# A change to a kernel

A Trainium2 kernel in raw Bass. Each change is traced through the code before it is run; then its result is given, and at the end why.

## The inputs

From the reference program:

~~~python
D_MODEL = 1024
BATCH = 1
SEQ = 512
DEPTH = 2
N_A = DEPTH // 2
N_B = DEPTH - N_A
N_HEADS = 16
HEAD_DIM = D_MODEL // N_HEADS
CONV_W = 31
FFN_DIM = 2816
FFN_CONV_W = 3
PLE_DIM = 256
Q_BLOCK = 128
LN_EPS = 1e-5
DN_ALPHA = (2.0 * DEPTH) ** 0.25
DN_BETA = (8.0 * DEPTH) ** -0.25
DEPTH_2 = 1
HEAD_DIM_2 = 64
ROPE_DIM = HEAD_DIM_2 // 4
ROPE_THETA = 500000.0
DIFF_HEADS = 4
DIFF_V_DIM = 2 * HEAD_DIM_2
NSA_HEADS = 8
NSA_KV_HEADS = 2
NSA_GROUP = NSA_HEADS // NSA_KV_HEADS
N_BRANCH = 3
CMP_BLOCK = 32
CMP_STRIDE = 16
CMP_HIDDEN = 4 * HEAD_DIM_2
SEL_BLOCK = 64
SEL_TOP_N = 16
WINDOW = 512
D_FF = 2816
SEL_Q_CHUNK = 64
MIX_WIDTH = DIFF_HEADS * DIFF_V_DIM + NSA_HEADS * HEAD_DIM_2
IN_SIZES = (DIFF_HEADS * 2 * HEAD_DIM_2, DIFF_HEADS * 2 * HEAD_DIM_2, DIFF_HEADS * DIFF_V_DIM,
            NSA_HEADS * HEAD_DIM_2) + (NSA_KV_HEADS * HEAD_DIM_2,) * 6 + (NSA_HEADS * N_BRANCH,)
IN_WIDTH = sum(IN_SIZES)
EPS = 1e-6
NEG_INF = -1e30
FORCE_SCORE = 1e9
def setup_inputs(seed=0):
    out = dict(first_inputs(seed))
    for name, value in second_inputs(seed + 1).items():
        if name != "x":
            out[name + "_2"] = value
    return out
def setup_inputs(seed=0):
    import zlib
    import numpy as np
    out = dict(_drawn_inputs(seed))
    spreads = {}
    factors = {'a_pw1_b': 4.302,
     'a_ln_g': 4.801,
     'a_ln_b': 4.452,
     'ffn_conv_b': 6.452,
     'lambda_k2_2': 40.875,
     'cmp_pe_k_2': 25.554,
     'a_pw2_b': 3.458}
    for name, (base, spread) in spreads.items():
        noise = np.random.default_rng([zlib.crc32(name.encode()), seed]).standard_normal(out[name].shape)
        drawn = base * np.exp(spread * noise) if base else spread * noise
        out[name] = jnp.asarray(drawn.astype(out[name].dtype))
    for name, factor in factors.items():
        out[name] = (out[name] * factor).astype(out[name].dtype)
    return out
~~~

## The kernel

This version passes the check below. Parts that the changes do not touch are left out, as marked.

~~~python
from contextlib import ExitStack
import concourse.bass as bass
from concourse import mybir
F32 = mybir.dt.float32
F32R = mybir.dt.float32r
BF16 = mybir.dt.bfloat16
ACT = mybir.ActivationFunctionType
ALU = mybir.AluOpType
AX_X = mybir.AxisListType.X
P = 128
S = 512
D = 1024
KT = D // P
LAST = KT - 1
F = 2816
FT = F // P
# ... lines 17 to 45 left out
SLOTS = 4
TAIL = 2
PAD = 2 * P
LEAD = SLOTS - 1
# ... lines 50 to 63 left out
CHUNK = {}
NCHUNKS = 0
for _n, _k in COUNTS:
    CHUNK[_n] = NCHUNKS
# ... lines 68 to 81 left out
ROWS = ["pw2_b", "mix_g0", "mix_b0", "ffn_g0", "ffn_b0", "mix_g1", "mix_b1", "ffn_g1", "ffn_b1", "ff1_post", "mix_post",
# ... lines 83 to 98 left out
NITEMS = len(ITEMS)
# ... lines 100 to 116 left out
PARTS = [(3,), (2, 0), (1,)]
# ... lines 118 to 122 left out
SEVEN_FROM = (2, 2, 4, 4)
SEVENS = [(FT - n) // 2 for n in SEVEN_FROM]
PAIRED = (1, 1, 2, 2)
QH = KT // 2
MIX_S1, MIX_S2, MIX_S3 = 1, 0, 2
def build_block(nc, ws, xT, xN, pT, params, consts, rope, w1, rows, out):
    with ExitStack() as ctx:
        def sb(name, shape, dt=F32):
            return ctx.enter_context(nc.sbuf_tensor(name, shape, dt))
        def sem(name):
            return ctx.enter_context(nc.semaphore(name))
# ... lines 134 to 136 left out
        raw, = overlay([("raw", [P, SLOTS, 1024], F32)])
        wL = sb("wL", [P, SLOTS, 1024], F32R)
# ... lines 139 to 204 left out
        def pc(name, n=0, w=1):
            return par[:, bass.ds(PCOL[name] + n, w)]
# ... lines 207 to 211 left out
        raw_loaded = [sem(f"raw_loaded{j}") for j in range(SLOTS)]
        high_ready = sem("high_ready")
        low_ready = sem("low_ready")
        chunk_done = sem("chunk_done")
# ... lines 216 to 226 left out
        log_ready = sem("log_ready")
        rstd_ready = sem("rstd_ready")
        normed = sem("normed")
# ... lines 230 to 236 stand in the diff
        pre_sum = sem("pre_sum")
        stat_step = sem("stat_step")
        post_std = sem("post_std")
# ... lines 240 to 269 left out
        h_made = sem("h_made")
        h_high = sem("h_high")
        h_ready = sem("h_ready")
# ... lines 273 to 278 stand in the diff
        product_done = sem("product_done")
        first_kept = sem("first_kept")
        seven_sum = sem("seven_sum")
# ... lines 282 to 349 left out
        def rope_parts(i):
            name, h = ITEMS[i][1:]
            ring = cosine[:, ROPES.index(i) % 2, :]
# ... lines 353 to 376 left out
        def seven_at(inst, t):
            return sum(a * b for a, b in zip(SEVENS[:inst], PAIRED)) + t
        def plain_gates(inst):
            return sum(SEVEN_FROM[:inst]) + sum(a for a, b in zip(SEVENS[:inst], PAIRED) if b == 1)
        def seven_lows(inst):
# ... lines 382 to 387 stand in the diff
            if n < 2:
                return tmpR[:, 4 + 2 * n, :], tmpR[:, 5 + 2 * n, :], tmp[:, 5 + 2 * n, :]
            return rowR[:, 0, :], rowR[:, 1, :], b_row[:, S:D]
        def half_bank(b):
            return ps[b][:, 0:S // 2]
        def x_quarter(t, kh, th):
# ... lines 394 to 399 stand in the diff
        @block.sync
        def _(sp_e):
            sp_e.dma_start(raw[:, 0, :], ws[0]).then_inc(raw_loaded[0], 16)
            for k in range(KT):
                sp_e.dma_start(tmp[:, k, :], xT[k * P:k * P + P, :]).then_inc(x_loaded[k], 16)
                if k == FIRST_TILES - 1:
                    sp_e.dma_start(raw[:, 1, :], ws[1]).then_inc(raw_loaded[1], 16)
            sp_e.dma_start(raw[:, 2, :], ws[2]).then_inc(raw_loaded[2], 16)
            sp_e.dma_start(con[:], consts).then_inc(in_loaded, 16)
            sp_e.dma_start(par[:], params).then_inc(in_loaded, 16)
            sp_e.dma_start(raw[:, 3, :], ws[3]).then_inc(raw_loaded[3], 16)
            def load(t, j):
                c = t * SLOTS + j
                sp_e.wait_ge(chunk_done, c - SLOTS + 1)
                sp_e.dma_start(raw[:, j, :], ws[bass.ds(c, 1)].rearrange("o p n -> (o p) n"))\
                    .then_inc(raw_loaded[j], 16)
            def shift(n):
                j = n % 2
                if n >= 2:
                    sp_e.wait_ge(conv_done, n - 1)
                sp_e.wait_ge(glu_banks_free, n + 3)
                for c in range(LANES):
                    g = gpad[GROUP * c:GROUP * c + GROUP, j, 0:WIDE]
                    windows = bass.AP(g.tensor, g.offset, [g.ap[0], (1, LANES), g.ap[1]])
                    sp_e.dma_start(shifted[:, j, c, :], windows).then_inc(g_shifted[j], 16)
            for n in range(KT):
                c = SLOTS + 2 * n
                load(c // SLOTS, c % SLOTS)
                if n < LAST:
# ... lines 429 to 439 stand in the diff
            for half in range(2):
                w = slice(half * S, half * S + S)
                sp_e.wait_ge(block_taken, 8 * FULL["down3"] + 2 * (QT - 1) + half + 1)
                sp_e.dma_start(out[(QT - 1) * P:QT * P, w], xr[:, QT - 1, w]).then_inc(out_done, 16)
            sp_e.wait_ge(out_done, 16 * (QT + 1))
        @block.gpsimd
        def _(pool):
            def split(t, j):
                pool.wait_ge(high_ready, t * SLOTS + (j + 1))
                pool.tensor_tensor(wL[:, j, :], raw[:, j, :], fp(wH[:, j, :]), ALU.subtract).then_inc(low_ready, 1)
            def conv_part(n):
                j = n % 2
                pool.wait_ge(conv_free, n + 1)
                for i in range(1, pool_taps(n)):
# ... lines 454 to 459 left out
                    pool.tensor_tensor(pool_sum[:, j, :], first, prods[:, i, :], ALU.add).then_inc(pool_added, 1)
            def splits(lo, hi):
                up, down = -(-lo // SLOTS) * SLOTS, hi // SLOTS * SLOTS
                for c in range(lo, up):
                    split(c // SLOTS, c % SLOTS)
                with pool.Fori(up // SLOTS, down // SLOTS) as t:
                    for j in range(SLOTS):
                        split(t, j)
                for c in range(down, hi):
                    split(c // SLOTS, c % SLOTS)
            def low_of_last_sum(u, j, t):
# ... lines 471 to 483 stand in the diff
                    for i in (d0, d0 + 1):
                        split(i // SLOTS, i % SLOTS)
                    return d0 + 2
                with pool.Fori(0, SEVENS[inst]) as t:
                    for i in (c + 2, c + 3):
                        pool.wait_ge(high_ready, t * SLOTS + (i + 1))
                        pool.tensor_tensor(wL[:, i % SLOTS, :], raw[:, i % SLOTS, :], fp(wH[:, i % SLOTS, :]), ALU.subtract)\
                            .then_inc(low_ready, 1)
                return CHUNK[f"down{inst}"] + 2
# ... lines 493 to 501 left out
            lo, hi = hybrid0 + LEAD, hybrid0 + LEAD + NITEMS
            begun = 2 * KT + SLOTS
            for inst in range(3):
                splits(begun, CHUNK[f"gateup{inst}"] + 2 * SEVEN_FROM[inst] + (2 if PAIRED[inst] == 1 else 0))
                begun = plain_splits(inst)
            splits(begun, lo)
            for i in ROPES:
                whole, high, low = rope_parts(i)
                pool.wait_ge(rope_high, ROPES.index(i) + 1)
                pool.tensor_tensor(low, whole, fp(high), ALU.subtract).then_inc(rope_low, 1)
            pool.wait_ge(low_ready, hi)
            splits(hi, CHUNK["gateup3"] + 2 * SEVEN_FROM[3])
            splits(plain_splits(3), NCHUNKS)
        @block.tensor
        def _(pe):
# ... lines 517 to 521 left out
            def tile_product(bank, c, slot, rH=xH, rL=xL):
# ... lines 523 to 526 left out
                mm.then_inc(chunk_done, 1)
            def first_pair(b0, b1, c):
                def tile(i, b, k):
# ... lines 530 to 532 left out
                    if k == KT - 1:
                        mm.then_inc(chunk_done, 1)
# ... lines 535 to 567 left out
            def first_chunks(outs, c, name, xname, src, turn_at, fill):
# ... lines 569 to 575 left out
                for h in range(2):
                    for k in range(KT):
# ... lines 578 to 582 left out
                        for i, b in enumerate(outs):
                            mm = three(b[:, HALF[h]], ((c + i) % SLOTS, slice(k * P, k * P + P)), xH[:, k, HALF[h]],
                                       xL[:, k, HALF[h]], k == 0, k == KT - 1)
                            if h == 1 and k == KT - 1:
                                mm.then_inc(chunk_done, 1)
# ... lines 588 to 592 left out
            def full_product(name, nk, rH, rL, ready, banks_free, begun=()):
                c0 = CHUNK[name]
                def one_k(k):
# ... lines 596 to 603 left out
                    mm.then_inc(chunk_done, 1)
                def last_chunks():
                    pe.wait_ge(low_ready, c0 + nk)
                    ready(nk - 1)
                    for q in range(QT):
                        for k in range(nk - TAIL, nk):
# ... lines 610 to 613 left out
                            if q == QT - 1:
                                mm.then_inc(chunk_done, 1)
# ... lines 616 to 683 left out
            def paired_products(inst, t, j):
                u = seven_at(inst, j)
                s0, s1 = ((CHUNK[f"gateup{inst}"] + 2 * SEVEN_FROM[inst] + 2 * j + i) % SLOTS for i in range(2))
# ... lines 687 to 721 left out
            def seven_products(inst, t):
                u = seven_at(inst, 0)
                s0, s1 = ((CHUNK[f"gateup{inst}"] + 2 * SEVEN_FROM[inst] + 2 + i) % SLOTS for i in range(2))
# ... lines 725 to 762 left out
            def ffn(inst, xname):
# ... lines 764 to 781 left out
                cp = c0 + 2 * SEVEN_FROM[inst]
# ... lines 783 to 1151 left out
            for h in range(DIFF_HEADS):
# ... lines 1153 to 1155 left out
                pe.wait_ge(rope_low, ROPES.index(8 + 3 * h) + 1)
# ... lines 1157 to 1165 left out
            for i in range(DIFF_HEADS, MAPS + 1):
                j, branch = (i - DIFF_HEADS) // 2, (i - DIFF_HEADS) % 2
                ends = j and not branch
                if i < MAPS:
                    pe.wait_ge(rope_low, ROPES.index(19 + j) + 1)
# ... lines 1171 to 1195 left out
        def _(act):
            def load_p(layer):
                act.dma_start(pf[:], pT[layer].rearrange("(k p) t -> p k t", p=P)).then_inc(p_loaded, 16)
            def high(c, t=0):
                act.wait_ge(raw_loaded[c % SLOTS], t * 16 + 16 * (c // SLOTS + 1))
                act.activation(wH[:, c % SLOTS, :], raw[:, c % SLOTS, :], ACT.Copy).then_inc(high_ready, 1)
            def high_after(c, t=0):
                act.wait_ge(chunk_done, t * SLOTS + (c + 1))
# ... lines 1204 to 1226 left out
            def conf_norm():
# ... lines 1228 to 1243 left out
                for q in range(QT):
                    t = slice(q * P, q * P + P)
                    for b in range(2):
                        act.wait_ge(c_back, 2 * q + b + 1)
                        for n in range(4 * b, 4 * b + 4):
                            o = n % 4 * P
                            act.activation(tmp[:, n, t], ps[2 * q + b][:, o:o + P], ACT.Silu, scale=pc("aln_g", n),
                                           bias=pc("aln_b", n)).then_inc(affine, 1)
                            if n % 2:
# ... lines 1253 to 1259 stand in the diff
                               bias=cc("eps", 2)[:, eps:eps + 1]).then_inc(stat_step, 1)
                steps[0] += 1
                act.wait_ge(stat_step, steps[0])
                ins = act.activation(figure(name, q, to), figure(name, q, 9), ACT.Exp, scale=-0.5)
# ... lines 1264 to 1268 left out
            def deviation(name, q):
# ... lines 1270 to 1274 left out
                act.sem_inc(post_std, 1)
# ... lines 1276 to 1282 left out
            def post_block(name, q):
                if q < QT - 1:
                    act.wait_ge(block_done, (QT - 1) * FULL[name] + q + 1)
                else:
                    act.wait_ge(chunk_done, CHUNK[name] + dict(COUNTS)[name])
# ... lines 1288 to 1291 left out
                act.sem_inc(post_std, 1)
# ... lines 1293 to 1322 left out
            def mix_norm(layer):
                name, xname = ("pw2", "wo")[layer], f"mix{layer}"
                c0 = CHUNK[f"ple{layer}"]
                def keep(q):
                    if q < QT - 1:
                        act.wait_ge(proj_done, (QT - 1) * layer + q + 1)
                    else:
                        act.wait_ge(chunk_done, c0 + 2)
# ... lines 1331 to 1347 left out
            def ple(layer):
# ... lines 1349 to 1355 left out
                for b in range(8):
                    if b < 7:
                        act.wait_ge(gate_done, 7 * layer + b + 1)
                    else:
                        act.wait_ge(chunk_done, c0 + KT + 2)
# ... lines 1361 to 1370 left out
            def ffn(inst):
# ... lines 1372 to 1374 left out
                cp = c0 + 2 * base
# ... lines 1376 to 1391 left out
                for f in range(base):
                    if PAIRED[inst] == 1 or c0 + 2 * f + LEAD < cp:
                        high_after(c0 + 2 * f)
                    else:
                        act.wait_ge(chunk_done, c0 + 2 * f + 1)
# ... lines 1397 to 1403 left out
                def seven_highs(t):
                    high(cs, t)
                    act.wait_ge(w_mixed, t * 4 + (4 * u + 2))
                    high(cs + 1, t)
                    act.wait_ge(w_mixed, t * 4 + (4 * u + 3))
                    high_mixed(MIX_S2)
                    high_mixed(MIX_S1)
                    if inst < 2:
                        act.wait_ge(w_mixed, t * 4 + (4 * u + 4))
                        high_mixed(MIX_S3)
                    act.wait_ge(chunk_done, t * 4 + (cp + 1))
                    plain_gate(0, t * 2 + base, t, base)
                    if inst >= 2:
                        act.wait_ge(w_mixed, t * 4 + (4 * u + 4))
                        high_mixed(MIX_S3)
                def seven_gates(t, last=False):
                    high(cp + 4, t)
                    act.wait_ge(product_done, t * 5 + (5 * u + 1))
                    act.activation(tmp[:, 3, HALF[0]], half_bank(6), ACT.Copy).then_inc(first_kept, 1)
                    if last:
                        act.wait_ge(product_done, t * 5 + (5 * u + 2))
                        high_h(0)
                    high(cp + 5, t)
                    act.wait_ge(chunk_done, t * 4 + (cs + 1))
# ... lines 1428 to 1431 left out
                    if last:
# ... lines 1433 to 1440 left out
                        act.activation(tmp[:, 1, HALF[1]], tmp[:, 1, HALF[1]], ACT.Silu).then_inc(seven_gate, 1)
                def high_h(f):
# ... lines 1443 to 1455 stand in the diff
                    ba, g, kept = half_bank(seven_banks(j)[0]), tmp[:, j, :], tmp[:, 2 + j, HALF[0]]
                    act.wait_ge(product_done, t * 10 + (5 * (u + j) + 1))
                    act.activation(kept, ba, ACT.Copy).then_inc(first_kept, 1)
                    if last:
                        high(d0)
                        act.wait_ge(product_done, t * 10 + (5 * (u + j) + 2))
# ... lines 1462 to 1465 left out
                    act.wait_ge(chunk_done, t * 4 + (cp + 2 * j + 1))
                    act.activation(g[:, HALF[0]], ba, ACT.Silu).then_inc(seven_gate, 1)
                    if last:
# ... lines 1469 to 1471 left out
                if PAIRED[inst] == 2:
                    paired_highs(0, 0)
                    with act.Fori(0, count - 1) as t:
# ... lines 1475 to 1477 left out
                    paired_gates(count - 1, 1, last=True)
                else:
                    with act.Fori(0, count - 1) as t:
# ... lines 1481 to 1483 left out
                    seven_gates(count - 1, last=True)
                high(d0 + 2)
                act.wait_ge(product_done, 5 * seven_at(inst + 1, 0))
                high_h(4)
                act.wait_ge(chunk_done, d0)
# ... lines 1489 to 1538 left out
            def copy_qkv(p, j, which):
                act.wait_ge(chunk_done, CHUNK["qkv"] + 3 * p + which + 1)
# ... lines 1541 to 1548 left out
                act.sem_inc(q_free, 1)
            def copy_values(p, j):
# ... lines 1551 to 1553 left out
                act.sem_inc(q_free, 1)
# ... lines 1555 to 1585 left out
            act.sem_inc(q_free, 1)
# ... lines 1587 to 1597 left out
            load_row("mix_g1", g_row)
# ... lines 1599 to 1603 left out
            load_row("ffn_g1", g_row)
            load_row("ffn_b1", b_row[:])
# ... lines 1606 to 1616 left out
            pre_block("down1", "ff1_pre", 3)
            high_after(CHUNK["gateup2"] - 1)
            high_tiles("ff1_pre", 1, 0, 4, gain="ff1_pre")
# ... lines 1620 to 1626 stand in the diff
                post_block(name, 0)
                post_block(name, 1)
                pre_block(name, xname, 0)
# ... lines 1630 to 1638 left out
            halve_row("ff1_post")
            ffn(2)
            post_and_pre("down2", "mix_pre", "hybrid")
            act.wait_ge(chunk_done, CHUNK["down2"] + FT)
# ... lines 1643 to 1650 left out
            def copy_turned_item(i):
# ... lines 1652 to 1657 left out
                else:
# ... lines 1659 to 1661 left out
                    if name == "dv":
                        act.wait_ge(item_read[b], FINISHED[i])
                        act.sem_inc(dv_ready, 1)
            def high_part(i):
                whole, high_, low = rope_parts(i)
                act.wait_ge(roped, ROPES.index(i) + 1)
# ... lines 1668 to 1785 left out
        def _(dve):
# ... lines 1787 to 1844 left out
            def shift_block(xname, q):
                dve.wait_ge(x_normed, QT * TURN[xname] + q + 1)
                dve.tensor_tensor(xr[:, q, :], xg[:, q, :], b_row[:], ALU.add).then_inc(res_step, 1)
# ... lines 1848 to 1852 left out
            def update_block(name, q):
# ... lines 1854 to 1858 left out
                for half in range(2):
                    w = slice(half * S, half * S + S)
                    dve.wait_ge(gained, 8 * POST_OF[name] + 2 * q + half + 1)
                    dve.scalar_tensor_tensor(xr[:, q, w], ps[2 * q + half], figure(name, q, 4), xr[:, q, w], ALU.mult,
                                             ALU.add).then_inc(block_taken, 1)
# ... lines 1864 to 1891 left out
            def mix_x(to, a, b, op):
                dve.tensor_tensor(sumX[:, to, :, :], a, b, op).then_inc(x_mixed, 1)
# ... lines 1894 to 1951 left out
            def ffn(inst, xname):
                c0 = CHUNK[f"gateup{inst}"]
                base, count = SEVEN_FROM[inst], SEVENS[inst]
                cp = c0 + 2 * base
                cs = cp + 2
                s0, s1 = cs % SLOTS, (cs + 1) % SLOTS
                u = seven_at(inst, 0)
                dve.sem_inc(h_made, 2)
                def older_taps(to, src, f, t, at):
                    dve.wait_ge(tap2, t * 2 + (FT * inst + at + 1))
                    for tap in (1, 0):
                        back = FCONV_W - 1 - tap
                        dve.scalar_tensor_tensor(to[:, back:S], src[:, 0:S - back], pc(f"fcw{inst}", f * FCONV_W + tap),
                                                 to[:, back:S], ALU.mult, ALU.add).then_inc(tap10, 1)
                        if tap == 1:
                            dve.wait_ge(tap10, t * 4 + (2 * FT * inst + 2 * at + 1))
                def plain_first(f):
# ... lines 1969 to 1971 left out
                    dve.wait_ge(chunk_done, c0 + 2 * f + 2)
                    dve.tensor_tensor(whole_h(f), ps[5 + 2 * (f % 2)][:], tmp[:, f % 2, :], ALU.mult).then_inc(h_made, 1)
                def paired_sums(t, j):
                    c = cp + 2 * j
                    s0, s1 = c % SLOTS, (c + 1) % SLOTS
                    parts = [mixed_parts(j % 2, n) for n in range(3)]
# ... lines 1978 to 2009 stand in the diff
                    low_mixed(MIX_S1, 2)
                if inst >= 2:
# ... lines 2012 to 2025 left out
                def mix_weights(t):
                    for s, c in ((s0, cs), (s1, cs + 1)):
                        dve.wait_ge(raw_loaded[s], t * 16 + 16 * (c // SLOTS + 1))
                    a11, a12 = raw[:, s0, 0:S], raw[:, s0, S:2 * S]
                    a21, a22 = raw[:, s1, 0:S], raw[:, s1, S:2 * S]
                    sums = [sumW[:, n, 1, :] for n in range(3)]
                    dve.tensor_tensor(sums[MIX_S1], a11, a21, ALU.add).then_inc(w_mixed, 1)
                    dve.wait_ge(w_mixed, t * 4 + (4 * u + 1))
                    dve.tensor_tensor(a21, a21, a22, ALU.add).then_inc(w_mixed, 1)
                    dve.wait_ge(w_mixed, t * 4 + (4 * u + 2))
                    dve.tensor_tensor(sums[MIX_S2], a21, a11, ALU.add).then_inc(w_mixed, 1)
                    dve.wait_ge(w_mixed, t * 4 + (4 * u + 3))
                    dve.tensor_tensor(sums[MIX_S3], sums[MIX_S2], a12, ALU.add).then_inc(w_mixed, 1)
                    def low_slot(s, c):
                        dve.wait_ge(high_ready, t * 4 + (c + 1))
                        dve.tensor_tensor(wL[:, s, :], raw[:, s, :], fp(wH[:, s, :]), ALU.subtract).then_inc(seven_low, 1)
                    def low_mixed(n, made):
                        dve.wait_ge(w_mix_high, t * 3 + (3 * u + made))
                        dve.tensor_tensor(mixW[:, n, 1, :], sums[n], fp(mixW[:, n, 0, :]), ALU.subtract).then_inc(seven_low, 1)
                    dve.wait_ge(w_mixed, t * 4 + (4 * u + 4))
# ... lines 2046 to 2052 left out
                def plain_h(t):
                    dve.wait_ge(gate_act, t + (plain_gates(inst) + base + 1))
                    dve.wait_ge(chunk_done, t * 4 + (cp + 2))
                    dve.tensor_tensor(whole_h(t * 2 + base), ps[5][:], tmp[:, 0, :], ALU.mult).then_inc(h_made, 1)
                def seven_h(t, last=False):
# ... lines 2058 to 2062 left out
                    dve.wait_ge(product_done, t * 5 + (5 * u + 2))
                    dve.tensor_tensor(w, half_bank(7), kept, ALU.subtract).then_inc(seven_sum, 1)
                    dve.wait_ge(product_done, t * 5 + (5 * u + 3))
                    dve.wait_ge(seven_sum, t * 5 + (5 * u + 1))
                    dve.tensor_tensor(kept, w, half_bank(4), ALU.subtract).then_inc(seven_sum, 1)
                    dve.wait_ge(product_done, t * 5 + (5 * u + 4))
                    dve.wait_ge(seven_sum, t * 5 + (5 * u + 2))
                    dve.tensor_tensor(h[:, HALF[1]], half_bank(5), kept, ALU.add).then_inc(seven_sum, 1)
                    if last:
                        low_h(0)
                    dve.wait_ge(product_done, t * 5 + (5 * u + 5))
# ... lines 2074 to 2076 left out
                    dve.wait_ge(chunk_done, t * 4 + (cs + 2))
                    dve.tensor_tensor(h[:, HALF[0]], half_bank(5), w, ALU.add).then_inc(seven_sum, 1)
# ... lines 2079 to 2085 left out
                def paired_h(t, j, last=False):
                    h = whole_h(t * 2 + (base + j))
                    v = u + j
# ... lines 2089 to 2095 stand in the diff
                        dve.wait_ge(product_done, t * 10 + (5 * v + n))
# ... lines 2097 to 2109 stand in the diff
                    dve.tensor_tensor(h[:, HALF[1]], be, kept, ALU.add).then_inc(seven_sum, 1)
                    if last:
                        low_h(0)
                    else:
                        low_mixed(MIX_S2, 1)
                        low_slot(1)
                    produced(5)
                    dve.tensor_tensor(g[:, HALF[1]], bc, w, ALU.subtract).then_inc(seven_sum, 1)
                    if not last:
                        low_mixed(MIX_S1, 2)
                    dve.wait_ge(chunk_done, t * 4 + (cp + 2 * j + 2))
                    dve.tensor_tensor(h[:, HALF[0]], be, w, ALU.add).then_inc(seven_sum, 1)
# ... lines 2122 to 2124 left out
                if PAIRED[inst] == 2:
                    with dve.Fori(0, count - 1) as t:
# ... lines 2127 to 2129 left out
                    paired_h(count - 1, 1, last=True)
                else:
                    with dve.Fori(0, count - 1) as t:
# ... lines 2133 to 2137 left out
                    seven_h(count - 1, last=True)
# ... lines 2139 to 2141 left out
            dve.sem_inc(conv_free, 2)
            sums = (ps[6][:], ps[7][:])
            steps = dve_taps(0) + 2
            def finish_conv(n):
                dve.wait_ge(conv_done, n + 1)
                dve.wait_ge(taps, steps * n + dve_taps(n) + 2)
                dve.tensor_tensor(tmp[:, n, :], tmp[:, n, :], ps[4 + n % 2][:], ALU.add).then_inc(conv_free, 1)
                dve.wait_ge(conv_free, n + 3)
                dve.sem_inc(src_ready, 1)
            def gate(n):
                j = n % 2
                dve.wait_ge(glu_sig, n + 1)
                dve.wait_ge(chunk_done, 2 * n + 2)
# ... lines 2155 to 2158 left out
                dve.scalar_tensor_tensor(gpad[:, j, CONV_W - 1:], ps[2 * j + 1][:], pc("pw1_ba", n), sq[j],
                                         ALU.add, ALU.mult).then_inc(glu_banks_free, 1)
            for n in range(KT):
# ... lines 2162 to 2165 left out
                for i in range(dve_taps(n)):
# ... lines 2167 to 2174 left out
                    if i == 0:
                        ins = dve.tensor_scalar(sums[0], g, w, pc("dw_b", n), ALU.mult, ALU.add)
                    elif i == 1:
                        ins = dve.tensor_scalar(sums[1], g, w, None, ALU.mult)
                    else:
                        ins = dve.scalar_tensor_tensor(sums[i % 2], g, w, sums[i % 2], ALU.mult, ALU.add)
# ... lines 2181 to 2185 left out
                dve.tensor_tensor(tmp[:, n, :], sums[0], pool_sum[:, j, :], ALU.add).then_inc(taps, 1)
                dve.wait_ge(taps, steps * n + dve_taps(n) + 1)
                dve.tensor_tensor(tmp[:, n, :], sums[1], tmp[:, n, :], ALU.add).then_inc(taps, 1)
            finish_conv(KT - 1)
# ... lines 2190 to 2210 stand in the diff
                    centre_block("down0", q)
            low_tiles("ffn0", 0, 0, 2, shift="ffn_b0")
            centre_block("down0", 3)
            low_tiles("ffn0", 0, 2, 4, shift="ffn_b0")
            low_tiles("ffn0", 1, 0, 4, shift="ffn_b0")
            for q in range(QT):
                finish_block("down0", q)
            def scan(p, n, h, i, qt, o, w):
                dve.wait_ge(rest_ready, p * 6 + (2 * n + h + 1))
                left = ps[2 * n + h][:, o:o + w][:, ::-1]
                dve.tensor_tensor_scan(left, left, zero[:, 0:1].broadcast_to([P, w]), 1.0, ALU.mult, ALU.add)\
# ... lines 2222 to 2233 left out
            def pair(p, bank, more=True):
# ... lines 2235 to 2244 left out
                m = bass.ds(p, 1)
# ... lines 2246 to 2251 left out
            low_keys(0)
            with dve.Fori(0, KT - 1) as p:
                pair(p, value_bank(0))
# ... lines 2255 to 2271 stand in the diff
            finish_block("down1", 0)
            centre_block("down1", 1)
            finish_block("down1", 1)
# ... lines 2275 to 2296 left out
            dve.tensor_reduce(st[:, 128:130], st[:, 0:2 * DH].rearrange("p (a d) -> p a d", a=2), AX_X, ALU.add)\
                .then_inc(lam_steps, 1)
            hybrid0 = CHUNK["hybrid"]
            def take_item(i):
                kind, name, h = ITEMS[i]
                b = item_bank(i)
                dve.wait_ge(chunk_done, hybrid0 + i + 1)
# ... lines 2304 to 2316 left out
            def finish_copy(i):
                dve.wait_ge(chunk_done, hybrid0 + i + 1)
                b = item_bank(i)
                blk = (blk_k, blk_v)[i]
                for odd in range(2):
                    r = slice(DH * odd, DH * odd + DH)
                    for g in range(2):
                        src = ps[b][DH * g:DH * g + DH, :].rearrange("p (c s two) -> p s c two", s=8, two=2)
                        for half in range(2):
                            pe_ = par[r, PCOL[("pe_k", "pe_v")[i]] + 8 * half:][:, 0:8]\
                                .unsqueeze(2).broadcast_to([DH, 8, NC])
                            dve.tensor_tensor(blk[r, 8 * half:8 * half + 8, g, :], src[:, :, half:half + NC, odd], pe_,
                                              ALU.add).then_inc(item_read[b], 1)
                dve.wait_ge(item_read[b], FINISHED[i])
                dve.sem_inc(blocks_ready, 1)
            def finish_rope(i):
# ... lines 2333 to 2337 left out
                dve.tensor_tensor(rope_parts(i)[0], ps[b], cosine[:, r % 2, :], ALU.add).then_inc(item_read[b], 1)
                dve.wait_ge(item_read[b], FINISHED[i])
                dve.sem_inc(roped, 1)
# ... lines 2341 to 2376 left out
            def maxima(i):
                for t, qt in enumerate(TILES):
                    last = [part for part in PARTS if qt in part][0]
                    for m in range(2):
                        dve.wait_ge(s_ready[m], QT * i + max(SCORE_POS[i >= DIFF_HEADS][m].index(q)
# ... lines 2382 to 2384 left out
            def combine(h):
# ... lines 2386 to 2397 left out
                for t, qt in enumerate(TILES):
                    f = slice(PROB_COL[qt], PROB_COL[qt] + qt * P + P)
                    dve.wait_ge(scaled, QT * h + t + 1)
                    dve.scalar_tensor_tensor(prob[:, 0, f], prob[:, 0, f], st[:, 16 + 2 * t:17 + 2 * t], prob[:, 1, f],
                                             ALU.mult, ALU.add).then_inc(weights_ready, 1)
            def scale_weights(i):
                j, branch = (i - DIFF_HEADS) // 2, (i - DIFF_HEADS) % 2
                base = 2 * DIFF_HEADS + 3 * (i - DIFF_HEADS)
                for step, (lo, hi) in enumerate(((0, 2), (2, 6), (6, 8))):
                    dve.wait_ge(p_exp, 8 * i + hi)
                    dve.reciprocal(st[:, 16 + lo:16 + hi], st[:, 8 + lo:8 + hi]).then_inc(coef_ready, 1)
# ... lines 2409 to 2426 left out
            def compressed_maxima():
                dve.wait_ge(cmp_scored, 2)
                dve.wait_ge(pads_ready, 3)
                for g in range(2):
                    dve.tensor_tensor(pc_n[:, :, :, g, 0:NC],
                                      ps[6 + g].rearrange("p (q j c) -> p q j c", j=4, q=QT)[:, :, :, 0:NC],
                                      over_pairs("cadd"), ALU.add).then_inc(cmp_steps, 1)
# ... lines 2434 to 2438 left out
            def compressed_weights():
                dve.wait_ge(cmp_exp, 1)
                dve.tensor_reduce(st[:, 192:224], cmaps, AX_X, ALU.add).then_inc(cmp_sum, 1)
# ... lines 2442 to 2472 left out
            for i in range(DIFF_HEADS, MAPS + 1):
# ... lines 2474 to 2489 left out
                if ends:
                    n = 2 * j - 2
                    dve.wait_ge(x_high, XV["mixer"] + n + 1)
                    dve.scalar_tensor_tensor(xL[:, n, :], ps[sum_bank(j)], pc("subln"), fp(xH[:, n, :]), ALU.mult,
                                             ALU.subtract).then_inc(x_ready, 1)
# ... lines 2495 to 2501 stand in the diff
            update_block("wout", 3)
            low_tiles("ff2_pre", 0, 2, 4, gain="ff2_pre")
# ... lines 2504 to 2508 left out
def lay_out(inputs):
# ... lines 2510 to 2516 left out
    def mixed(*ws):
        return np.stack([by_output(w) for w in ws], axis=1).reshape(-1, P, KT * P)
# ... lines 2519 to 2528 left out
    parts = [mixed(a["a_pw1_w"][0][:, D:], a["a_pw1_w"][0][:, :D]), by_k(a["a_pw2_w"][0])]
# ... lines 2530 to 2538 left out
    ws = np.concatenate(parts, axis=0)
# ... lines 2540 to 2573 left out
    rows = np.stack([np.broadcast_to(row[n], (P, D)) for n in ROWS])
# ... lines 2575 to 2615 left out
~~~

## The check

Each version is built for the chip and then run in the instruction-level simulator with its race detector on. The run must end, and the outputs must be finite and agree with the reference within bounds. A version can fail by a data race, a semaphore race, a deadlock, NaN or inf, wrong values, a read of memory that it has not written, or a refusal by the build. The simulator fills memory that was never written with NaN and refuses most reads of bytes that still belong to an earlier tile.

## Change 1, to the kernel above

~~~diff
--- before.py
+++ after.py
@@ -230,7 +230,8 @@
         affine = sem("affine")
         block_done = sem("block_done")
         block_taken = sem("block_taken")
-        row_loaded = {n: sem(f"row_{n}") for n in ROWS}
+        gain_row_loaded = sem("gain_row_loaded")
+        shift_row_loaded = sem("shift_row_loaded")
         row_halved = sem("row_halved")
         neg_mean = sem("neg_mean")
         post_sum = sem("post_sum")
@@ -273,6 +274,10 @@
         x_mixed = sem("x_mixed")
         x_mix_high = sem("x_mix_high")
         w_mixed = sem("w_mixed")
+        w_added = [sem(f"w_added{j}") for j in range(2)]
+        parts_begun = sem("parts_begun")
+        part_loaded = [sem(f"part_loaded{j}") for j in range(2)]
+        part_added = [sem(f"part_added{j}") for j in range(2)]
         w_mix_high = sem("w_mix_high")
         seven_low = sem("seven_low")
         late_low = sem("late_low")
@@ -382,6 +387,10 @@
             return 5 * seven_at(2, 0) + 4 * (seven_at(inst, 0) - seven_at(2, 0))
         def seven_banks(j):
             return (2, 3, 0, 1) if j == 0 else (6, 7, 4, 5)
+        def paired_before(inst):
+            return seven_at(inst, 0) - seven_at(2, 0)
+        def mixes_before(inst):
+            return 4 * seven_at(2, 0) + 2 * paired_before(inst)
         def mixed_parts(j, n):
             if j:
                 return mixW[:, n, 0, :], mixW[:, n, 1, :], sumW[:, n, 1, :]
@@ -394,6 +403,13 @@
             return t[:, QH * kh:QH * kh + QH, HALF[th]]
         def whole_h(f):
             return hW[:, bass.ds(f, 1), :].rearrange("p o t -> p (o t)")
+        GAIN_ROWS = ["mix_g0", "ffn_g0", "mix_g1", "ffn_g1", "ff1_post", "mix_post", "ff2_post"]
+        SHIFT_ROWS = ["pw2_b", "mix_b0", "ffn_b0", "mix_b1", "ffn_b1"]
+        def row_there(engine, name):
+            if name in GAIN_ROWS:
+                engine.wait_ge(gain_row_loaded, 16 * GAIN_ROWS.index(name) + 16)
+            else:
+                engine.wait_ge(shift_row_loaded, 16 * SHIFT_ROWS.index(name) + 16)
         block = ctx.enter_context(nc.Block())
         def fp(ap):
             return ap.bitcast(F32)
@@ -429,11 +445,43 @@
                     load(c // SLOTS, c % SLOTS + 1)
                 shift(n)
             load(c // SLOTS, c % SLOTS + 1)
-            with sp_e.Fori(1 + 2 * KT // SLOTS, NCHUNKS // SLOTS) as t:
-                for j in range(SLOTS):
-                    load(t, j)
-            for j in range(NCHUNKS % SLOTS):
-                load(NCHUNKS // SLOTS, j)
+            def loads(lo, hi):
+                up, down = -(-lo // SLOTS) * SLOTS, hi // SLOTS * SLOTS
+                if up >= down:
+                    for c in range(lo, hi):
+                        load(c // SLOTS, c % SLOTS)
+                    return
+                for c in range(lo, up):
+                    load(c // SLOTS, c % SLOTS)
+                with sp_e.Fori(up // SLOTS, down // SLOTS) as t:
+                    for j in range(SLOTS):
+                        load(t, j)
+                for c in range(down, hi):
+                    load(c // SLOTS, c % SLOTS)
+            def load_part(inst, t, j):
+                c = CHUNK[f"gateup{inst}"] + 2 * SEVEN_FROM[inst] + 2 * j
+                sp_e.wait_ge(product_done, t * 10 + (5 * seven_at(inst, j) - 6))
+                sp_e.dma_start(mixed_parts(j, MIX_S1)[2], ws[bass.ds(t * SLOTS + c, 1), :, 0:S].rearrange("o p n -> (o p) n"))\
+                    .then_inc(part_loaded[j], 16)
+            def load_early(inst, t, j):
+                c = CHUNK[f"gateup{inst}"] + 2 * SEVEN_FROM[inst] + 2 * j
+                sp_e.wait_ge(seven_low, t * 8 + (seven_lows(inst) + 4 * j - 4))
+                for i in (c, c + 1):
+                    sp_e.dma_start(raw[:, i % SLOTS, :], ws[bass.ds(t * SLOTS + i, 1)].rearrange("o p n -> (o p) n"))\
+                        .then_inc(raw_loaded[i % SLOTS], 16)
+                load_part(inst, t, j)
+            begun = SLOTS + 2 * KT
+            for inst in (2, 3):
+                cp = CHUNK[f"gateup{inst}"] + 2 * SEVEN_FROM[inst]
+                loads(begun, cp + 2)
+                load_part(inst, 0, 0)
+                loads(cp + 2, cp + SLOTS)
+                load_part(inst, 0, 1)
+                with sp_e.Fori(1, SEVENS[inst]) as t:
+                    for j in range(2):
+                        load_early(inst, t, j)
+                begun = CHUNK[f"down{inst}"]
+            loads(begun, NCHUNKS)
             for q in range(QT - 1):
                 sp_e.wait_ge(block_taken, 8 * FULL["down3"] + 2 * q + 2)
                 sp_e.dma_start(out[q * P:q * P + P, :], xr[:, q, :]).then_inc(out_done, 16)
@@ -471,13 +519,28 @@
                 high, low, whole = mixed_parts(j % 2, MIX_S3)
                 pool.wait_ge(w_mix_high, t * 6 + (3 * (u + j) + 3))
                 pool.tensor_tensor(low, whole, fp(high), ALU.subtract).then_inc(late_low, 1)
+            def add_parts(inst, j, t):
+                c = CHUNK[f"gateup{inst}"] + 2 * SEVEN_FROM[inst] + 2 * (j % 2)
+                s, i, n = (c + 1) % SLOTS, j % 2, t + j // 2
+                pool.wait_ge(raw_loaded[s], n * 16 + 16 * ((c + 1) // SLOTS + 1))
+                pool.sem_inc(parts_begun, 1)
+                pool.dma_start(raw[:, s, 0:S], raw[:, s, S:2 * S], accum_op=ALU.add).then_inc(w_added[i], 16)
+                pool.wait_ge(part_loaded[i], n * 16 + (8 * paired_before(inst) + 16))
+                pool.sem_inc(parts_begun, 1)
+                pool.dma_start(mixed_parts(i, MIX_S1)[2],
+                               ws[bass.ds(n * SLOTS + (c + 1), 1), :, 0:S].rearrange("o p n -> (o p) n"),
+                               accum_op=ALU.add).then_inc(part_added[i], 16)
             def plain_splits(inst):
                 c = CHUNK[f"gateup{inst}"] + 2 * SEVEN_FROM[inst] + 2
                 if PAIRED[inst] == 2:
                     u = seven_at(inst, 0)
+                    add_parts(inst, 0, 0)
+                    add_parts(inst, 1, 0)
                     low_of_last_sum(u, 0, 0)
                     with pool.Fori(0, SEVENS[inst] - 1) as t:
+                        add_parts(inst, 2, t)
                         low_of_last_sum(u, 1, t)
+                        add_parts(inst, 3, t)
                         low_of_last_sum(u, 2, t)
                     low_of_last_sum(u, 1, SEVENS[inst] - 1)
                     d0 = CHUNK[f"down{inst}"]
@@ -1253,7 +1316,8 @@
                                 act.wait_ge(affine, KT * q + n + 1)
                                 act.activation(cH[:, n - 1:n + 1, t], tmp[:, n - 1:n + 1, t], ACT.Copy).then_inc(c_high, 1)
             def load_row(name, to):
-                act.dma_start(to, rows[ROWS.index(name)]).then_inc(row_loaded[name], 16)
+                loaded = gain_row_loaded if name in GAIN_ROWS else shift_row_loaded
+                act.dma_start(to, rows[ROWS.index(name)]).then_inc(loaded, 16)
             steps = [0]
             def inverse_std(name, q, total, to, eps):
                 act.activation(figure(name, q, 9), figure(name, q, total), ACT.Ln, scale=1.0 / D,
@@ -1443,13 +1507,17 @@
                     act.activation(hH[:, f:f + 2, :], hW[:, f:f + 2, :], ACT.Copy).then_inc(h_high, 2)
                 def paired_highs(t, j):
                     c = cp + 2 * j
+                    m = j % 2
+                    of_parity = t * 16 + (8 * paired_before(inst) + 16 * (j // 2) + 16)
                     high(c, t)
-                    act.wait_ge(w_mixed, t * 8 + (4 * (u + j) + 2))
+                    act.wait_ge(w_added[m], of_parity)
                     high(c + 1, t)
-                    act.wait_ge(w_mixed, t * 8 + (4 * (u + j) + 3))
-                    for n, made in ((MIX_S2, 3), (MIX_S1, 1), (MIX_S3, 4)):
+                    act.wait_ge(w_mixed, t * 4 + (mixes_before(inst) + 2 * j + 1))
+                    for n in (MIX_S2, MIX_S1, MIX_S3):
+                        if n == MIX_S1:
+                            act.wait_ge(part_added[m], of_parity)
                         if n == MIX_S3:
-                            act.wait_ge(w_mixed, t * 8 + (4 * (u + j) + 4))
+                            act.wait_ge(w_mixed, t * 4 + (mixes_before(inst) + 2 * j + 2))
                         high_part, _, whole = mixed_parts(j % 2, n)
                         act.activation(high_part, whole, ACT.Copy).then_inc(w_mix_high, 1)
                 def paired_gates(t, j, last=False):
@@ -1620,7 +1688,7 @@
             act.wait_ge(res_step, RES_STEPS[3])
             load_row("ff1_post", g_row)
             def halve_row(name):
-                act.wait_ge(row_loaded[name], 16)
+                row_there(act, name)
                 act.activation(g_row, g_row, ACT.Copy, scale=0.5).then_inc(row_halved, 1)
             def post_and_pre(name, xname, following):
                 high(CHUNK[following] + 1)
@@ -1978,32 +2046,26 @@
                     a11, a12 = raw[:, s0, 0:S], raw[:, s0, S:2 * S]
                     a21, a22 = raw[:, s1, 0:S], raw[:, s1, S:2 * S]
                     def made(n):
-                        dve.wait_ge(w_mixed, t * 8 + (4 * (u + j) + n))
-                    def first_two():
-                        for s, i in ((s0, c), (s1, c + 1)):
-                            dve.wait_ge(raw_loaded[s], t * 16 + 16 * (i // SLOTS + 1))
-                        dve.tensor_tensor(parts[MIX_S1][2], a11, a21, ALU.add).then_inc(w_mixed, 1)
+                        dve.wait_ge(w_mixed, t * 4 + (mixes_before(inst) + 2 * j + n))
+                    def two_sums():
+                        dve.wait_ge(raw_loaded[s0], t * 16 + 16 * (c // SLOTS + 1))
+                        dve.wait_ge(w_added[j % 2], t * 16 + (8 * paired_before(inst) + 16 * (j // 2) + 16))
+                        dve.tensor_tensor(parts[MIX_S2][2], a21, a11, ALU.add).then_inc(w_mixed, 1)
                         made(1)
-                        dve.tensor_tensor(a21, a21, a22, ALU.add).then_inc(w_mixed, 1)
-                    def last_two():
-                        made(2)
-                        dve.tensor_tensor(parts[MIX_S2][2], a21, a11, ALU.add).then_inc(w_mixed, 1)
-                        made(3)
                         dve.tensor_tensor(parts[MIX_S3][2], parts[MIX_S2][2], a12, ALU.add).then_inc(w_mixed, 1)
                     def low_slot(n):
                         if n == 0:
-                            made(4)
+                            made(2)
                         s = (s0, s1)[n]
                         dve.wait_ge(high_ready, t * 4 + (c + n + 1))
                         dve.tensor_tensor(wL[:, s, :], raw[:, s, :], fp(wH[:, s, :]), ALU.subtract).then_inc(seven_low, 1)
                     def low_mixed(n, at):
                         dve.wait_ge(w_mix_high, t * 6 + (3 * (u + j) + at))
                         dve.tensor_tensor(parts[n][1], parts[n][2], fp(parts[n][0]), ALU.subtract).then_inc(seven_low, 1)
-                    return first_two, last_two, low_slot, low_mixed
+                    return two_sums, low_slot, low_mixed
                 def first_sums():
-                    first_two, last_two, low_slot, low_mixed = paired_sums(0, 0)
-                    first_two()
-                    last_two()
+                    two_sums, low_slot, low_mixed = paired_sums(0, 0)
+                    two_sums()
                     low_slot(0)
                     low_mixed(MIX_S2, 1)
                     low_slot(1)
@@ -2089,7 +2151,7 @@
                     ba, bb, bc, be = (half_bank(b) for b in seven_banks(j))
                     kept, w, g = tmp[:, 2 + j, HALF[0]], tmp[:, 2 + j, HALF[1]], tmp[:, j, :]
                     if not last:
-                        first_two, last_two, low_slot, low_mixed = paired_sums(t, j + 1)
+                        two_sums, low_slot, low_mixed = paired_sums(t, j + 1)
                     def summed(n):
                         dve.wait_ge(seven_sum, t * 10 + (5 * v + n))
                     def produced(n):
@@ -2097,13 +2159,11 @@
                     dve.wait_ge(first_kept, t * 2 + (v + 1))
                     produced(2)
                     dve.tensor_tensor(w, bb, kept, ALU.subtract).then_inc(seven_sum, 1)
-                    if not last:
-                        first_two()
                     produced(3)
                     summed(1)
                     dve.tensor_tensor(kept, w, bc, ALU.subtract).then_inc(seven_sum, 1)
                     if not last:
-                        last_two()
+                        two_sums()
                         low_slot(0)
                     produced(4)
                     summed(2)
@@ -2190,21 +2250,21 @@
             conf_norm()
             ple_parts(0)
             dve.wait_ge(xN_loaded, 16 * QT)
-            dve.wait_ge(row_loaded["pw2_b"], 16)
+            row_there(dve, "pw2_b")
             for q in range(QT):
                 dve.scalar_tensor_tensor(xr[:, q, :], xr[:, q, :], ALPHA, b_row[:], ALU.mult, ALU.add).then_inc(res_step, 1)
             dve.wait_ge(res_step, QT)
-            dve.wait_ge(row_loaded["mix_g0"], 16)
+            row_there(dve, "mix_g0")
             for q in range(QT):
                 add_block("pw2", q)
                 centre_block("pw2", q)
             for h in range(2):
                 low_tiles("mix0", h, 0, 4, shift="mix_b0")
-            dve.wait_ge(row_loaded["mix_b0"], 16)
+            row_there(dve, "mix_b0")
             ple(0)
             ffn(0, "mix0")
-            dve.wait_ge(row_loaded["ffn_g0"], 16)
-            dve.wait_ge(row_loaded["ffn_b0"], 16)
+            row_there(dve, "ffn_g0")
+            row_there(dve, "ffn_b0")
             for q in range(QT):
                 add_block("down0", q)
                 if q < 3:
@@ -2255,17 +2315,17 @@
             pair(KT - 1, value_bank(KT - 1), more=False)
             ple_parts(1)
             dve.wait_ge(res_step, RES_STEPS[1])
-            dve.wait_ge(row_loaded["mix_g1"], 16)
+            row_there(dve, "mix_g1")
             for q in range(QT):
                 add_block("wo", q, ALPHA)
                 centre_block("wo", q)
             for h in range(2):
                 low_tiles("mix1", h, 0, 4, shift="mix_b1")
-            dve.wait_ge(row_loaded["mix_b1"], 16)
+            row_there(dve, "mix_b1")
             ple(1)
             ffn(1, "mix1")
-            dve.wait_ge(row_loaded["ffn_g1"], 16)
-            dve.wait_ge(row_loaded["ffn_b1"], 16)
+            row_there(dve, "ffn_g1")
+            row_there(dve, "ffn_b1")
             add_block("down1", 0)
             centre_block("down1", 0)
             add_block("down1", 1)
@@ -2495,7 +2555,7 @@
                     dve.wait_ge(x_high, XV["mixer"] + n + 2)
                     dve.tensor_tensor(xL[:, n + 1, :], ps[sum_bank(j - 1)], fp(xH[:, n + 1, :]), ALU.subtract)\
                         .then_inc(x_ready, 1)
-            dve.wait_ge(row_loaded["mix_post"], 16)
+            row_there(dve, "mix_post")
             for q in range(3):
                 update_block("wout", q)
             low_tiles("ff2_pre", 0, 0, 2, gain="ff2_pre")
~~~

### Trace

1. The hunks in order.
 - Twelve row semaphores become `gain_row_loaded` and `shift_row_loaded`. `w_added[2]`, `parts_begun`, `part_loaded[2]` and `part_added[2]` are new, so the semaphore total falls by three.
 - `paired_before`, `mixes_before`, `GAIN_ROWS`, `SHIFT_ROWS` and `row_there` are new.
 - SP: `loads`, `load_part` and `load_early` replace the plain loop, touching `raw` slots and the S1 whole buffer.
 - Pool: `add_parts` issues two accumulating DMAs per pair.
 - ACT: `load_row` and `paired_highs` change their semaphores and counts.
 - DVE: two of four sums are removed, `two_sums` moves after `produced(3)`, and the row waits are renamed.

2. Arithmetic of the sums. The old code made S1=a11+a21, a21:=a21+a22, S2=a21+a11, S3=S2+a12. The new code loads `ws[c][:,0:S]` (a11) into `mixed_parts(j, MIX_S1)[2]` and accumulates `ws[c+1][:,0:S]` (a21). Pool adds `raw[:, s, S:2*S]` into `raw[:, s, 0:S]`. DVE makes S2 and S3. S1 reads a21 from DRAM, so the slot's change does not reach it. The values agree.

3. Counts. `SEVENS`=(10,10,9,9), so `seven_at` is 0,10,20,38 and `paired_before` is 0 and 18. `w_mixed` is 4·20=80 before inst 2, then 2 per pair. At t=0,j=0 `made(1)` waits 81; at t=8,j=1 it waits 32+80+2+1=115, after 17 pairs (114). Inst 3 starts at 80+36=116. `w_added[m]` for inst 3 starts at 8·18=144=9·16. For ACT's j=2 at t, `16*(j//2)` adds one round. All agree.

4. Chunk coverage. `begun`=20 equals the old Fori start 5·4. For inst 2, `loads` reach cp+1, then cp+2 and cp+3; `up>=down` holds for cp%4 of 0 or 2, and the straight loop covers the rest. `load_early` for t=1..8 covers cp+4..cp+35. CHUNK down = c0+44 = cp+36, where `begun` resumes. No chunk is skipped or doubled.

5. Can `load_early` overwrite a raw slot still read? For pair v it waits `seven_low` of 4(v-1) on that scale, so both `low_slot`s of pair v-2 are done. Those waited on `high_ready` of both chunks, followed `two_sums` in DVE order, and `two_sums` waited on `w_added`. The readers of a11, a12, a21 and a22, and Pool's DMA, are all behind it. First trip: t=1,j=0 waits `seven_lows(2)`+4, pair 0's lows from `first_sums`. Closed.

6. Can `load_part` overwrite an S1 operand that PE still reads? High, low and whole indices (tmpR 6,7; tmp 7) suggest that low overlays whole. The wait is 5v-6 = 5(v-2)+4, the fourth product of pair v-2. The DVE sums show its use: w=P1 with P2; `kept` takes bank bc after P3; `be` after P4 goes to h, and `be` is read again after the last chunk. This fits P4 being the S1 product: h second half needs U2+M5+M7, and `be` later holds M7+M4. So P4 done frees S1's low. For t=0,j=1 the wait is 99, P4 of inst 1's last pair, which used `sumW`'s S1. Closed as far as printed.

7. The old load waited for `chunk_done`, and that also protected wH. Can `high(c + 1, t)` now overwrite wH[s1] while PE runs the last product of pair v-2? In `paired_gates` for pair v-1, ACT waits `product_done` of 5(v-1)+1 before the kept copy. The call site of `paired_highs` after the first is in lines left out. Three lines in the Fori region and the `if last:` branch that issues `high(d0)` at this point fit a call for the next pair right there. The Trainium skill's tensor page says matmuls complete in program order, so P1 of v-1 done means all of v-2 done. `low_slot` writes wL after `produced(3)` of v-1. Closed on that placement; its line is unseen.

8. The accumulating DMAs. The skill's DMA page warns that an accumulate beside another access loses data, that two DMAs on one queue are unordered, and that accumulation belongs to GpSimd. The first add waits `raw_loaded[s]` and its source and destination columns are disjoint. The second waits `part_loaded[i]`, so a11 has landed. Both are issued from Pool. Readers: ACT's `high(c+1)` and DVE wait `w_added`; ACT's S1 copy waits `part_added`; DVE's S1 low waits `w_mix_high`. `parts_begun` has no waiter. Closed.

9. Can increments of the next round meet a wait early? `w_added` for v+2 needs `raw_loaded` of v+2, issued after `seven_low` of v, which needs `high_ready(c+1)`, past ACT's wait. `part_added` of v+2 likewise follows S1's low of v. Pool passed `part_loaded` of v before issuing the add ACT needed. One DMA is in flight per semaphore.

10. Is there a cycle? SP for v needs lows of v-2 and P4 of v-2; those need loads only up to v-1 in SP order. Pool's `add_parts` for v precedes `low_of_last_sum` of v-1. It waits on SP's part load for v, which needs P4 of v-2, and that needs nothing from S3 of v-1. DVE reaches `two_sums` of v after P3 of v-1; P3 uses the a21+a22 slot, needing no S3 low. No cycle.

11. Rows. g_row loads follow the list for the printed part: mix_g1, ffn_g1, ff1_post. Each reload of one buffer must follow its reader, which waited for the former load, so two increments are not in flight. For shift rows, `row_there(dve, "mix_b0")` waits 32 before the block's use, and ffn_b0's load must follow that use. Some issuing lines are left out.

12. First use of tmp[:,7,:] in inst 2: SP has passed `load(cp+1)`, which waits `chunk_done` of cp-2, six chunks into gateup2. x tiles are made by then; plain gates use tmp 0 and 1. Overlays of tmp and sumW with attention buffers are left out, so only PE's progress orders those.

13. The riskiest new access is the early load with its wH consequence, closed by the `product_done` wait before the kept copy. The S1 reload is closed by 5v-6. No certain fault stands; the forecast is a pass, with a race through an unseen overlay as the residue.

Verdict before the run: it passes the check (chance of passing: 77 in 100).

### Result

The version failed with a data race.

~~~text
RaceCondition: Single-core race (core 0)
WRITE(raw) without proper synchronization with prior op READ(wL) which is PE instruction #6828, but this WRITE is only synchronized with PE instructions through #6825. The current op is SDMA packets on HWDGE queue of SP (qSPDynamicHW) engines 0,1,2,3,4,5,6,7,8,9,10,11,12,13,14,15 (#264 on engine 0).
Prior Instruction I-6125 :  PE Matmult out=[dt.float32@banks_set+1024:[[4096, 128], [1, 256]]] in=[dt.float32r@xH_set:[[4096, 128], [1, 256]], dt.float32r@wL_set:[[4096, 128], [1, 128]]] start_tensor_calc=False stop_tensor_calc=False tile_size=(128, 128) tile_position=(0, 0) 
Current Instruction I-219 :  SP DMACopy out=[dt.float32@raw_set:[[4096, 128], [1, 1024]], R64[SP_bcreg0_lo:SP_bcreg0_hi]] in=[dt.float32@ws_set:R[SP_tmp_217][[1024, 128], [1, 1024]], R64[SP_bcreg0_lo:SP_bcreg0_hi]] queue=qSPDynamicHW mode=Copy oob_is_err=True cce_op=AluOpType.bypass single_packet=False ant_dge_precooked=True  update:S[raw_loaded0]+=16
~~~

## Trying a fix

The current operation is SP's load of a chunk into `raw` slot 0 in `load_early`; the prior one is PE #6828, a matmul reading slot 0 of `wL`. The SP write is ordered only after PE #6825. That names two tensors but one conflict, so `wL` likely lies over `raw`: lows are made in place, as the matching `tmpR`/`tmp` indices of `mixed_parts` also suggest. The changed wait, `seven_low` of 4(v-1), says the lows of pair v-2 exist, not that PE has read them. Step 5 stops there. The old `load` waited `chunk_done`. P3 likely uses the summed half of the second slot, and the two chunk-ending products a12 and a22, so no `product_done` count covers both slots. Each load needs `chunk_done` of t * SLOTS + (i - SLOTS + 1). `loads` has it; `load_part` has P4.

~~~diff
--- before.py
+++ after.py
@@ -466,6 +466,6 @@
             def load_early(inst, t, j):
                 c = CHUNK[f"gateup{inst}"] + 2 * SEVEN_FROM[inst] + 2 * j
-                sp_e.wait_ge(seven_low, t * 8 + (seven_lows(inst) + 4 * j - 4))
                 for i in (c, c + 1):
+                    sp_e.wait_ge(chunk_done, t * SLOTS + (i - SLOTS + 1))
                     sp_e.dma_start(raw[:, i % SLOTS, :], ws[bass.ds(t * SLOTS + i, 1)].rearrange("o p n -> (o p) n"))\
                         .then_inc(raw_loaded[i % SLOTS], 16)
~~~

Chunk t * 4 + i now follows PE's last read of its slot by chunk t * 4 + i - 4, the count of the plain `load`. PE needs the lows first, so the older readers of the slot stay ordered. No cycle appears: Pool's adds for pair v need PE through pair v-2, whose last low Pool issued earlier. The residue is a hidden fault in the S1 reload's overlay, the accumulating DMAs or the shared row semaphores. Chance of passing: 80 in 100.

The patched version passed the check.

The run confirms that waiting for `chunk_done` cures the fault, though the patched version was not run on a chip. It gives up the raw loads' early issue. The cause's "no `product_done` count covers both slots" goes too far: by step 7, P1 of pair v-1 done means all of v-2 done, so 5(v-1)+1 covers them, provided PE issues the pairs one after another; its lines are left out. The message shows that `raw` and `wL` share bytes, though the lines that place them are left out in part. The P3 reading rests on left-out lines. The S1 reload and row semaphores were not tested alone.

## Why change 1 failed

A write must be ordered after earlier reads of its bytes, by every engine that reads them; this rule comes from the message. Before the change, the `chunk_done` wait in `load` supplied that order. The printed code agrees that the bytes are shared: `low_slot(0)` calls `made(2)` before writing `wL[:, s, :]`, as it must if that write destroys the `a12` that S3 reads.

A chip would likely be harmed (not run), since the DMA page says that any semaphore wait happens on the issuing sequencer before dispatch, and SP's waits did not cover these matmuls, so late matmuls could read new weights.

The trace in hindsight. Step 5 failed. It asked whether `load_early` could overwrite a raw slot still read, listed the readers of a11, a12, a21 and a22 and Pool's DMA, and wrote "Closed". It assumed without checking that `raw` and `wL` are separate, so PE was never counted as a reader of the slot.

Step 7 noticed that the removed `chunk_done` wait protected more than raw, but tested only wH. For wL it looked at DVE's next write, not at SP's load.

Printed lines pointed to the sharing. Step 6 had already noted that the indices suggest that low overlays whole in `mixed_parts` (`tmpR[:, 5 + 2 * n, :]` and `tmp[:, 5 + 2 * n, :]`). `made(2)` before `low_slot(0)` suggests the same for the slots. A plain load waiting for PE, rather than for the split that reads raw, pointed there too.

Step 13 named the early load as the riskiest access but closed it with an ACT wait that does not order SP's load. The counts in steps 3 and 6 recount correctly. The patched version keeps `load_part` and its count as they were and passes.

To carry over. When a load's wait is moved from the last consumer's semaphore to an earlier producer's, list every engine the old wait covered and check whether the derived operand (here the low part) is written over the loaded buffer.
